# A change to a kernel

A Trainium2 kernel in Tile. Each change is traced through the code before it is run; then its result is given, and at the end why.

## The inputs

From the reference program:

~~~python
D_MODEL = 1024
BATCH = 1
SEQ = 512
DEPTH = 1
HEAD_DIM = 64
N_ATTN_HEADS = 8
N_DELTA_HEADS = 8
ATTN_WIDTH = N_ATTN_HEADS * HEAD_DIM
DELTA_WIDTH = N_DELTA_HEADS * HEAD_DIM
MIX_WIDTH = ATTN_WIDTH + DELTA_WIDTH
DILATED_BRANCHES = ((128, 1), (512, 4), (2048, 16))
PAD_UNIT = 2048
N_BUCKETS = 32
MAX_DISTANCE = 2048
CONV_WIDTH = 4
CHUNK = 64
D_FF = (8 * D_MODEL + 3 * 256 - 1) // (3 * 256) * 256
IN_WIDTH = 3 * ATTN_WIDTH + 4 * DELTA_WIDTH + 2 * N_DELTA_HEADS
EPS = 1e-6
NEG_INF = -1e30
DEPTH_2 = 2
A_HEADS = 4
A_DK = 128
A_DV = 128
A_WIDTH = A_HEADS * A_DV
B_HEADS = 4
B_DK = 64
B_DV = 128
B_QK = B_HEADS * B_DK
B_WIDTH = B_HEADS * B_DV
C_HEADS = 4
C_DK = 64
C_DV = 128
C_QK = C_HEADS * C_DK
C_WIDTH = C_HEADS * C_DV
GLA_RANK = 16
GLA_TAU = 16.0
N_BRANCH = 3
N_IN = 5 * A_WIDTH + 2 * B_QK + 2 * B_WIDTH + 2 * C_QK + 2 * C_WIDTH + 2 * GLA_RANK + N_BRANCH * D_MODEL
D_FF_2 = ((8 * D_MODEL + 3 * 256 - 1) // (3 * 256)) * 256
ROPE_BASE = 10000.0
def setup_inputs(seed=0):
    out = dict(first_inputs(seed))
    for name, value in second_inputs(seed + 1).items():
        if name != "x":
            out[name + "_2"] = value
    return out
def setup_inputs(seed=0):
    import zlib
    import numpy as np
    out = dict(_drawn_inputs(seed))
    spreads = {}
    factors = {}
    for name, (base, spread) in spreads.items():
        noise = np.random.default_rng([zlib.crc32(name.encode()), seed]).standard_normal(out[name].shape)
        drawn = base * np.exp(spread * noise) if base else spread * noise
        out[name] = __import__('jax').numpy.asarray(drawn.astype(out[name].dtype))
    for name, factor in factors.items():
        out[name] = (out[name] * factor).astype(out[name].dtype)
    return out
~~~

## The kernel

This version passes the check below. Parts that the changes do not touch are left out, as marked.

~~~python
import math
from contextlib import ExitStack
import numpy as np
import concourse.bass as bass
import concourse.tile as tile
from concourse import mybir
F32 = mybir.dt.float32
F32R = mybir.dt.float32r
U8 = mybir.dt.uint8
AF = mybir.ActivationFunctionType
ALU = mybir.AluOpType
P = 128
D = 1024
T = 512
KT = 8
NFF = 22
EPS = 1e-6
FFN_PARTS = ((0, 8), (8, 16), (16, 22))
N_T8 = 14
N_T2 = 8
AHEAD = 300
URGENT = 1000
HALVES = (slice(0, 256), slice(256, 512))
def cap(ap, off, dims):
    return bass.AP(ap.tensor, ap.offset + off, [list(ap.ap[0])] + [list(d) for d in dims])
class Dense:
    def __init__(self, extra=None):
        self.extra = extra
        self.items = []
        self.pos = 0
        self.debt = 0.0
    def add(self, label, cost, fn):
        self.items.append((label, cost, fn))
    def step(self):
        label, cost, fn = self.items[self.pos]
        self.pos += 1
        fn()
        if self.extra:
            self.extra.fill(1.0)
        return label, cost
    def need(self, label):
        names = [i[0] for i in self.items]
        last = max(i for i, n in enumerate(names) if n == label)
        while self.pos <= last:
            self.debt -= self.step()[1]
    def fill(self, us, end=None):
        self.debt = max(self.debt, -20.0) + us
        while self.debt > 0 and self.pos < len(self.items) and self.items[self.pos][0] != end:
            self.debt -= self.step()[1]
    def rest(self):
        while self.pos < len(self.items):
            self.step()
class Net:
    def __init__(self, ctx, tc, A, out, dbg=None):
        self.stages = None
        self.sums = []
        self.tc, self.nc, self.A, self.out, self.dbg = tc, tc.nc, A, out, dbg
        self.cp = ctx.enter_context(tc.tile_pool(name="cp", bufs=1))
        self.wp = ctx.enter_context(tc.tile_pool(name="wp", bufs=2))
        self.tp = ctx.enter_context(tc.tile_pool(name="tp", bufs=1))
        self.pp = ctx.enter_context(tc.tile_pool(name="pp", bufs=1, space=bass.MemoryType.PSUM))
        self.dp = ctx.enter_context(tc.tile_pool(name="dp", bufs=1, space=bass.MemoryType.DRAM))
    def t2(self, name, dt=F32):
        return self.tp.tile([P, T], dt, name=name, tag="t2", bufs=N_T2)
    def t8(self, name, dt=F32):
        return self.tp.tile([P, 4, T], dt, name=name, tag="t8", bufs=N_T8)
    def mm(self, name="mm"):
        return self.pp.tile([P, T], F32, name=name, tag="mm", bufs=3)
    def mx(self, name="mx"):
        return self.pp.tile([P, T], F32, name=name, tag="mx", bufs=5)
    def const(self, key, shape, dt=F32):
        t = self.cp.tile(list(shape), dt, name=key)
        self.nc.sync.dma_start(out=t, in_=self.A[key])
        return t
    def split(self, hi, lo, src):
        self.nc.scalar.copy(out=hi, in_=src)
        self.nc.vector.tensor_tensor(out=lo, in0=src, in1=hi.bitcast(F32), op=ALU.subtract)
    def strip(self, w, kn, n, zero=None, ahead=AHEAD):
        nc = self.nc
        raw = self.wp.tile([P, 1024], F32, name="raw", tag="raw", bufs=2)
        hi = self.wp.tile([P, 1024], F32R, name="whi", tag="whi", bufs=3)
        lo = self.wp.tile([P, 1024], F32R, name="wlo", tag="wlo", bufs=3)
# ... lines 83 to 89 left out
        return (hi[:, : kn * n].rearrange("p (k f) -> p k f", k=kn),
                lo[:, : kn * n].rearrange("p (k f) -> p k f", k=kn))
    def mm3(self, ps, w, a, first, last):
        m = self.nc.tensor.matmul
        m(out=ps, lhsT=w[0], rhs=a[0], start=first, stop=False)
        m(out=ps, lhsT=w[0], rhs=a[1], start=False, stop=False)
        return m(out=ps, lhsT=w[1], rhs=a[0], start=False, stop=last)
    def proj(self, w, act, kn, n=P, zero=None, tag="mm"):
        W = self.strip(w, kn, n, zero)
        ps = (self.mm if tag == "mm" else self.mx)()
        for k in range(kn):
            self.mm3(ps[:n], (W[0][:, k], W[1][:, k]), act(k), k == 0, k == kn - 1)
        return ps
    def pair(self, ws, act, kn, W=None):
        W = W or [self.strip(w, kn, P, ahead=2 * URGENT) for w in ws]
        ps = [self.mm() for _ in W]
# ... lines 106 to 114 left out
        return ps
    def go_on(self, last):
        if self.stages:
            with self.tc.issue_after(last.ins), self.tc.high_priority(offset=URGENT):
                next(self.stages, None)
    def last_pair(self, ws, act, kn, then, norm):
        W = [self.strip(w, kn, P) for w in ws]
        ps = [self.mm() for _ in ws]
# ... lines 123 to 135 left out
    def proj_tok(self, w, act, dst):
        ps = [self.mm(), self.mm()]
        W = [self.strip(w[half * 512:(half + 1) * 512], 4, 256) for half in range(2)]
        m = self.nc.tensor.matmul
        for tt in range(4):
            o = ps[tt // 2][:, (tt % 2) * 256:(tt % 2) * 256 + 256]
            sl = slice(tt * P, tt * P + P)
            for k in range(KT):
                a, (hi, lo) = act(k), W[k // 4]
                m(out=o, lhsT=a[0][:, sl], rhs=hi[:, k % 4], start=k == 0, stop=False)
                m(out=o, lhsT=a[0][:, sl], rhs=lo[:, k % 4], start=False, stop=False)
                m(out=o, lhsT=a[1][:, sl], rhs=hi[:, k % 4], start=False, stop=k == KT - 1)
        for b in range(2):
            dst(b, ps[b].rearrange("p (t f) -> p t f", t=2))
    def hact(self, k):
        return self.h[0][:, k], self.h[1][:, k]
    def setup(self):
        nc, cp, A = self.nc, self.cp, self.A
        self.eps = cp.tile([P, 1], F32, name="eps")
        nc.gpsimd.memset(self.eps, EPS)
        self.one = cp.tile([P, 1], F32, name="one")
        nc.gpsimd.memset(self.one, 1.0)
        self.scr = cp.tile([P, 1], F32, name="scr")
        self.mean = cp.tile([P, 1], F32, name="mean")
        nc.gpsimd.memset(self.mean, 1.0 / D)
        self.mean128 = cp.tile([P, P], F32, name="mean128")
        nc.gpsimd.memset(self.mean128, 1.0 / P)
        crow = self.t2("crow")[:KT, :P]
        nc.sync.dma_start(out=crow, in_=A["c"].rearrange("a (r f) -> (a r) f", f=P))
        self.ident = self.const("c_ident", [P, P])
        self.lm = cp.tile([P, 160], U8, name="lm")
        self.xd = self.dp.tile([2, P, 4 * T], F32, name="xd")
        self.V = [cp.tile([P, n], F32, name=f"V{i}") for i, n in enumerate((P, 104, 104))]
        self.cs = [cp.tile([P, KT], F32, name=f"cs{i}") for i in range(2)]
        ps = self.mx()
        nc.tensor.transpose(out=ps[:, :KT], in_=crow, identity=self.ident[:KT, :KT])
        nc.scalar.activation(out=self.cs[0], in_=ps[:, :KT], func=AF.Silu)
        self.cz = self.t2("cz")[:, :32 * KT]
        nc.gpsimd.memset(self.cz, 0.0)
        nc.vector.tensor_copy(out=cap(self.cz, 0, [[32, KT]]), in_=self.cs[0])
        self.mods = [self.dp.tile([12, T], F32, name=f"mods{i}") for i in range(3)]
        self.mod = [cp.tile([P, 48], F32, name=f"mod{i}") for i in range(3)]
        self.gain = [cp.tile([P, 16], F32, name=f"gain{i}") for i in range(3)]
    def put(self, rows, r0, ap):
        n = ap.shape[0] * (ap.shape[1] // P)
        self.nc.sync.dma_start(out=rows[r0:r0 + n], in_=ap.rearrange("a (r f) -> (a r) f", f=P))
    def load_rows(self):
        nc, A = self.nc, self.A
# ... lines 184 to 198 left out
    def setup2(self):
        nc, cp = self.nc, self.cp
# ... lines 201 to 208 left out
        V = self.V[2]
        lb = cp.tile([P, 4], F32, name="lb")
        olb = cp.tile([P, 4], F32, name="olb")
        e = cp.tile([P, 12], F32, name="lbe")
# ... lines 213 to 226 left out
    def ada(self, li, g, part):
        nc = self.nc
        w = self.A["w_ada"][0] if li == 0 else self.A["w_ada_2"][li - 1]
        cs = self.cs[min(li, 1)]
        if part == 0:
            self.acc = self.wp.tile([P, T], F32, name="acc", tag="acc", bufs=2)
        acc = self.acc
        for k in range(4 * part, 4 * part + 4):
            raw = self.wp.tile([P, T], F32, name="araw", tag="araw", bufs=2)
            nc.sync.dma_start(out=raw, in_=w[k * P:(k + 1) * P, T * g:T * g + T])
            if k == 0:
                nc.vector.tensor_scalar(out=acc, in0=raw, scalar1=cs[:, 0:1], scalar2=None, op0=ALU.mult)
            else:
                nc.vector.scalar_tensor_tensor(out=acc, in0=raw, scalar=cs[:, k:k + 1], in1=acc,
                                               op0=ALU.mult, op1=ALU.add)
        if part:
            self.sums.append((li, g, acc))
        elif self.sums:
            self.ada_sum()
    def ada_sum(self):
        nc = self.nc
        li, g, acc = self.sums.pop()
        ps = self.mx()
        row = self.t2("row")
        nc.tensor.matmul(out=ps[0:1], lhsT=self.one, rhs=acc, start=True, stop=True)
        nc.scalar.copy(out=row[0:1], in_=ps[0:1])
        nc.sync.dma_start(out=self.mods[li][g:g + 1], in_=row[0:1])
    def ada_rows(self, li, g0, g1):
        nc = self.nc
        if self.sums:
            self.ada_sum()
        n = (g1 - g0) * KT
        rows = self.t2("mrow")[:n, :P]
        nc.sync.dma_start(out=rows, in_=self.mods[li][2 * g0:2 * g1].rearrange("a (b f) -> (a b) f", f=P))
        ps = self.mx()
        nc.tensor.transpose(out=ps[:, :n], in_=rows, identity=self.ident[:n, :n])
        cols = slice(g0 * KT, g1 * KT)
        nc.vector.tensor_tensor(out=self.mod[li][:, cols], in0=ps[:, :n], in1=self.V[li][:, cols], op=ALU.add)
        for g in (1, 4):
            if g0 <= g < g1:
                self.ada_gain(li, g, slice(0, KT))
    def ada_gain(self, li, g, sl):
        i = g // 4
        b = lambda t, o: t[:, o + sl.start:o + sl.stop]
        gn = b(self.gain[li], i * KT)
        self.nc.vector.scalar_tensor_tensor(out=gn, in0=b(self.mod[li], g * KT), scalar=1.0, in1=b(self.V[li], 48 + 8 * i),
                                            op0=ALU.add, op1=ALU.mult)
        if li == 1 and g == 1:
            self.nc.vector.tensor_tensor(out=gn, in0=gn, in1=b(self.V[0], 64), op=ALU.mult)
    def ada_first(self):
        nc, A = self.nc, self.A
        v = nc.vector
        V, mod = self.V[0], self.mod[0]
# ... lines 280 to 323 left out
    def new_x(self):
        self.xt = [self.t8("x") for _ in range(2)]
    def x(self, f):
        return self.xt[f // 4][:, f % 4]
    def stash(self):
        for i in range(2):
            self.nc.sync.dma_start(out=self.xd[i], in_=self.xt[i].rearrange("p a b -> p (a b)"))
    def fetch(self):
        self.new_x()
        for i in range(2):
            self.nc.sync.dma_start(out=self.xt[i].rearrange("p a b -> p (a b)"), in_=self.xd[i])
    def stat(self, f, gained=False, sl=slice(0, T)):
        nc = self.nc
        if f == 0:
            self.sq = self.tp.tile([P, T], F32, name="sq", tag="sq", bufs=1)
            if gained:
                self.sqg = self.t8("sqg")[:, 0]
        for tot, sc in ((self.sq, None),) + (((self.sqg, self.V[0][:, 64 + f:65 + f]),) if gained else ()):
            t = tot if f == 0 else self.t2("sqt")
            nc.scalar.activation(out=t[:, sl], in_=self.x(f)[:, sl], func=AF.Square, scale=1.0 if sc is None else sc)
            if f:
                nc.vector.tensor_tensor(out=tot[:, sl], in0=tot[:, sl], in1=t[:, sl], op=ALU.add)
    def rstd(self, tot, lhs):
        nc = self.nc
        ps = self.mx()
        nc.tensor.matmul(out=ps, lhsT=lhs, rhs=tot, start=True, stop=True)
        r = self.t2("rstd")
        nc.scalar.activation(out=r, in_=ps, func=AF.Sqrt, bias=self.eps)
        nc.vector.reciprocal(out=r, in_=r)
        return r
    def means(self, tot, sl):
        n = (sl.stop - sl.start) // P
        ps = self.mx()
        for j in range(n):
            self.nc.tensor.matmul(out=ps[:, j:j + 1], lhsT=tot[:, sl.start + j * P:sl.start + j * P + P], rhs=self.mean,
                                  start=True, stop=True)
        return ps[:, :n]
    def rsqrt(self, out, src):
        self.nc.scalar.activation(out=out, in_=src, func=AF.Sqrt, bias=self.eps)
        self.nc.vector.reciprocal(out=out, in_=out)
    def col(self, n=4):
        return self.tp.tile([P, 4], F32, name="col", tag="col", bufs=4)[:, :n]
    def rcol(self, tot, sl):
        ps = self.means(tot, sl)
        c = self.col(ps.shape[1])
        self.rsqrt(c, ps)
        return c
    def spread(self, c):
        ps = self.mx()
        for j in range(c.shape[1]):
            self.nc.tensor.matmul(out=ps[:, j * P:(j + 1) * P], lhsT=cap(c, j, [[0, P]]), rhs=self.ident, start=True, stop=True)
        return ps[:, :c.shape[1] * P]
    def new_h(self):
        self.h = [self.tp.tile([P, KT, T], F32R, name=n, tag=n, bufs=1) for n in ("hh", "hl")]
    def make_h(self, gain, shift, r, sl=slice(0, T), ks=range(KT)):
        nc, h = self.nc, self.h
        for k in ks:
            t = self.t2("ht")[:, sl]
            nc.vector.scalar_tensor_tensor(out=t, in0=self.x(k)[:, sl], scalar=gain[:, k:k + 1], in1=r,
                                           op0=ALU.mult, op1=ALU.mult)
            nc.scalar.activation(out=h[0][:, k, sl], in_=t, func=AF.Identity, bias=shift[:, k:k + 1])
            nc.vector.scalar_tensor_tensor(out=h[1][:, k, sl], in0=t, scalar=shift[:, k:k + 1],
                                           in1=h[0][:, k, sl].bitcast(F32), op0=ALU.add, op1=ALU.subtract)
    def residual(self, f, ps, g, sl=slice(0, T)):
        self.nc.vector.scalar_tensor_tensor(out=self.x(f)[:, sl], in0=ps[:, sl], scalar=g[:, f:f + 1], in1=self.x(f)[:, sl],
                                            op0=ALU.mult, op1=ALU.add)
    def into_x(self, w, act, kn, gate, norm, gained=False, each=None):
        nc = self.nc
        nc.scalar.activation(out=self.scr, in_=self.one, func=AF.Sqrt)
# ... lines 393 to 397 left out
        def then(i, ps, sl):
            f = KT - 2 + i
            self.residual(f, ps, gate, sl)
            self.stat(f, gained, sl)
            if each:
                each(f, sl)
        self.last_pair([w[:, f * P:(f + 1) * P] for f in (KT - 2, KT - 1)], act, kn, then, norm)
    def norm(self, gain, shift):
        def norm(sl):
            ps = self.means(self.sq, sl)
            yield
            c = self.col(ps.shape[1])
            self.rsqrt(c, ps)
            if sl.start == 0:
                self.new_h()
            self.make_h(gain, shift, self.spread(c), sl)
        return norm
    def ffn(self, li, wg, wu, wd, norm, gained=False, extra=None, each=None):
        nc = self.nc
        extra = extra or Dense()
# ... lines 418 to 442 left out
    def attention_tables(self):
        nc, A = self.nc, self.A
        hot = self.t8("hot").rearrange("p a b -> p (a b)")
        rb, row = hot[:33, 640:648], hot[:8, 1024:1664]
# ... lines 447 to 449 left out
        self.toep = self.dp.tile([8, 640], F32, name="toep")
# ... lines 451 to 456 left out
    def mixer1(self, extra, norm):
        nc, A, V = self.nc, self.A, self.V[0]
        v = nc.vector
        W = A["w_in"][0]
        mask = lambda t: cap(t, 0, [[0, 4], [1, P]])
        four = lambda ap: ap.rearrange("p (t i) -> p t i", t=4)
        back = lambda t: cap(t, P - 1, [[P, 4], [-1, P]])
        consts = self.t2("consts")
        bones, dmask, off, i64 = [consts[:, P * i:P * i + n] for i, n in enumerate((P, P, P, 64))]
        for t, key in ((bones, "c_bones"), (dmask, "c_dmask"), (off, "c_off"), (i64, "c_i64")):
            nc.sync.dma_start(out=t, in_=A[key])
        dng = self.cp.tile([P, 1], F32, name="dng")
        for e in range(2):
            nc.sync.dma_start(out=dng[64 * e:64 * e + 64], in_=A["delta_norm_g"].rearrange("a d -> d a"))
        small = self.cp.tile([P, 16], F32, name="small")
        for i, key in enumerate(("a_log", "dt_bias")):
            nc.sync.dma_start(out=small[:, 8 * i:8 * i + 8], in_=bass.AP(A[key].tensor, A[key].offset, [[0, P], [1, 8]]))
        y = [[self.t8("ya", F32R) for _ in range(2)], None]
        gs = self.dp.tile([8, T], F32, name="gs")
        es = self.dp.tile([8, T], F32, name="es")
        bs = self.dp.tile([8, T], F32, name="bs")
        nts = self.dp.tile([32, P * P], F32, name="nts")
        ys = self.dp.tile([32, P * P], F32, name="ys")
# ... lines 480 to 483 left out
        rt = self.cp.tile([P, 4, 32], F32, name="rt")
        st = {}
        def gates():
# ... lines 487 to 522 left out
            R = self.t2("R")
# ... lines 524 to 545 left out
        def head_rstd(sqs):
# ... lines 547 to 553 left out
            c = self.tp.tile([P, 16], F32, name="hc", tag="hc", bufs=2)
# ... lines 555 to 564 left out
        def delta_norm(t):
            sqs = []
            for j in range(2):
                sqs.append(self.t2("dsq"))
                nc.scalar.activation(out=sqs[j], in_=qkv[j, t], func=AF.Square)
            for j, r in enumerate(head_rstd(sqs)):
                v.scalar_tensor_tensor(out=qkv[j, t], in0=qkv[j, t], scalar=0.125 if j == 0 else 1.0, in1=r,
                                       op0=ALU.mult, op1=ALU.mult)
# ... lines 573 to 611 left out
        def q_decay(t):
            eg = self.t2("eg")
            for e in range(2):
                nc.sync.dma_start(out=eg[64 * e:64 * e + 64],
                                  in_=bass.AP(es.tensor, es.offset + (2 * t + e) * T, [[0, 64], [1, T]]))
            v.tensor_tensor(out=q_all[:, t], in0=q_all[:, t], in1=eg, op=ALU.mult)
            nc.scalar.copy(out=st["egl"][:, t], in_=cap(eg, 63, [[64, 8]]))
        def solve():
            big = self.t8("solve").rearrange("p a b -> p (a b)")
            n, yy = big[:, :1024].rearrange("p (j i) -> p j i", j=32), big[:, 1024:].rearrange("p (j i) -> p j i", j=32)
            bt = self.cp.tile([P, 32], F32, name="bt")
# ... lines 623 to 630 left out
            tmp = self.tp.tile([P, T], F32, name="tmp", tag="sq", bufs=1)
# ... lines 632 to 671 left out
        def chunk(h, c):
            tt, r = c // 2, slice(64 * (c % 2), 64 * (c % 2) + 64)
            wv = st["W"][h // 4].rearrange("p a (h f) -> p a h f", h=4)
            return (wv[r, tt, h % 4, 0:64], wv[r, tt, h % 4, 64:128], kdec[r, tt, 64 * h:64 * h + 64],
                    qkm[h // 4][r, h % 4, P * tt + 64 * (c % 2):P * tt + 64 * (c % 2) + 64])
# ... lines 677 to 694 left out
        def states(fill):
            S = self.t8("S").rearrange("p a (b f) -> p (a b) f", b=2)
# ... lines 697 to 713 left out
        def z_in(t):
            ps = self.proj(W[:, 3072 + P * t:3072 + P * (t + 1)], self.hact, KT)
            if t == 0:
                zs["all"] = self.t8("zs")
            zs[t] = zs["all"][:, t]
            nc.scalar.activation(out=zs[t], in_=ps, func=AF.Silu)
        def delta_out(t):
# ... lines 721 to 723 left out
            S = st["S"]
# ... lines 725 to 744 left out
        qa, ka = {}, {}
        def va_in(half):
            def dst(b, ps):
                nc.scalar.copy(out=va[:, 2 * b:2 * b + 2, half * 256:half * 256 + 256], in_=ps)
            self.proj_tok(W[:, 1024 + 256 * half:1280 + 256 * half], self.hact, dst)
        def qa_in(t):
            ps = self.proj(W[:, P * t:P * t + P], self.hact, KT)
            qa[t] = self.t2("qa")
            nc.scalar.mul(out=back(qa[t]), in_=ps, mul=0.125)
        def ka_in(t):
            ps = self.proj(W[:, 512 + P * t:512 + P * t + P], self.hact, KT)
            ka[t] = self.t2("ka")
            nc.scalar.copy(out=ka[t], in_=ps)
        pv = {}
        def attend(h):
            t, e = h // 2, h % 2
            r = slice(64 * e, 64 * e + 64)
            B = self.t2("B")
            nc.sync.dma_start(out=B, in_=bass.AP(self.toep.tensor, self.toep.offset + h * 640, [[1, P], [1, T]]))
            pr = self.t8("pr")
            sm = self.tp.tile([P, 12], F32, name="sm", tag="sm", bufs=2)
# ... lines 766 to 797 left out
        C = 5.2
# ... lines 799 to 803 left out
        for half in range(2):
# ... lines 805 to 810 left out
        def wo_in(f):
            if f == 0:
                self.fetch()
            ps = self.proj(A["w_out"][0][:T, f * P:(f + 1) * P], lambda k: (y[0][0][:, k], y[0][1][:, k]), 4)
            self.residual(f, ps, self.mod[0][:, 16:24])
        for f in range(KT):
            d.add("wo", C / 2, lambda f=f: wo_in(f))
        st["egl"] = self.cp.tile([P, 4, 8], F32, name="egl")
# ... lines 819 to 835 left out
        d.need("va")
        def att(h, end):
            d.need(f"a{h // 2}")
            a = attend(h)
            next(a)
            d.fill(C, end)
            for _ in a:
                pass
# ... lines 844 to 847 left out
        for _ in steps:
# ... lines 849 to 868 left out
        outs = [delta_out(t) for t in range(4)]
# ... lines 870 to 878 left out
    def dump(self, name, ap):
        if self.dbg and name in self.dbg:
            self.nc.sync.dma_start(out=self.dbg[name], in_=ap)
# ... lines 882 to 895 left out
    def scan(self, R, tot, q, heads, S):
        nc = self.nc
        v = nc.vector
        four = lambda ap: ap.rearrange("p (t i) -> p t i", t=4)
        sizes = [0, 1, 2, 4, 8, 16]
        small, near, sd = {}, {}, {}
        v.tensor_tensor(out=R[:, 0:4:3], in0=cap(q, 0, [[0, 2], [1, T]]), in1=tot[:, 0:2], op=ALU.mult)
        for n, r in heads:
            S[n] = self.t8("S")
        for lv in range(10):
            s = (1 << lv) >> 1
            if 1 <= s <= 16:
# ... lines 908 to 910 left out
            for n, r in heads:
                if s <= 16:
# ... lines 913 to 925 left out
                    if s == 0:
                        sd[n] = self.tp.tile([P, P], F32, name="sd", tag="sd", bufs=2)
                        v.tensor_copy(out=sd[n], in_=ps)
                    else:
                        v.copy_predicated(out=four(sd[n]), mask=cap(self.lm, (lv - 1) * 32, [[0, 4], [1, 32]]), data=ps4)
                    if s == 16:
                        for b in range(4):
                            o = slice(32 * b, 32 * b + 32)
                            nc.scalar.copy(out=cap(S[n][o], 32 * b, [[T + P, 4], [1, 32]]), in_=four(sd[n][o]))
                elif s <= 64:
                    if s == 32:
                        near[n] = self.mx()
                    ps4 = four(near[n])
                    for b in range(P // s):
                        o, i = slice(s * b, s * b + s), s * (b ^ 1)
# ... lines 941 to 944 left out
                    if s == 64:
                        for s2 in (32, 64):
                            for b in range(P // s2):
                                o, i = slice(s2 * b, s2 * b + s2), s2 * (b ^ 1)
                                nc.scalar.copy(out=cap(S[n][o], i, [[T + P, 4], [1, s2]]), in_=ps4[o, :, i:i + s2])
                elif s == 128:
                    ps = self.mx()
                    for j in range(4):
                        i = j ^ 1
                        nc.tensor.matmul(out=ps[:, j * P:(j + 1) * P], lhsT=R[r, 1 + j % 2, j * P:(j + 1) * P],
                                         rhs=R[r, 3 - 3 * (j % 2), i * P:(i + 1) * P], start=True, stop=True)
                    nc.scalar.copy(out=cap(S[n], P, [[2 * T + 2 * P, 2], [T - P, 2], [1, P]]),
                                   in_=ps.rearrange("p (a b i) -> p a b i", a=2, b=2))
                else:
                    for b in range(2):
                        ps = self.mx()
                        for j in range(2):
                            nc.tensor.matmul(out=ps[:, j * 256:(j + 1) * 256],
                                             lhsT=R[r, 1 + b, (2 * b + j) * P:(2 * b + j + 1) * P],
                                             rhs=R[r, 3 - 3 * b, 256 * (1 - b):256 * (2 - b)], start=True, stop=True)
                        nc.scalar.copy(out=cap(S[n], 256 if b == 0 else 2 * T, [[T, 2], [1, 256]]),
                                       in_=ps.rearrange("p (j i) -> p j i", j=2))
            if 1 <= s <= 128:
                nb = T // (2 * s)
                base = 0 if s == 1 else 2 * T + T - 2 * T // s
                half = lambda c: cap(tot, base + c, [[T, 2], [2, nb], [0, s]])
                for row, c in ((2, 1), (0, 0)):
                    o = R[:, row:row + 2].rearrange("p a (b c s) -> p a b c s", c=2, s=s)[:, :, :, c]
                    v.tensor_tensor(out=o, in0=o, in1=half(1 - c), op=ALU.mult)
                if s < 128:
                    w = lambda c: cap(tot, base + c, [[T, 2], [2, nb]])
                    v.tensor_tensor(out=cap(tot, 2 * T + T - T // s, [[T, 2], [1, nb]]), in0=w(0), in1=w(1), op=ALU.mult)
            yield
    def mix(self, vt, hv, S):
        ps = self.mx()
        for j in range(4):
            self.nc.tensor.matmul(out=ps, lhsT=vt[:, j, hv * P:(hv + 1) * P], rhs=S[:, j], start=j == 0, stop=j == 3)
        return ps
    def head_out(self, o, gain, gate, y, h):
        nc = self.nc
        v = nc.vector
        sq = self.t2("hsq")
        nc.scalar.activation(out=sq, in_=o, func=AF.Square)
        r = self.rstd(sq, self.mean128)
        t = self.t2("hy")
        v.scalar_tensor_tensor(out=t, in0=o, scalar=gain, in1=r, op0=ALU.mult, op1=ALU.mult)
        v.tensor_tensor(out=t, in0=t, in1=gate, op=ALU.mult)
        self.split(y[0][:, h], y[1][:, h], t)
    def mixer2(self, l, norm):
        nc, A, V = self.nc, self.A, self.V[1 + l]
        v = nc.vector
        W = A["w_in_2"][l]
        li = 1 + l
        H = self.hact
        st = {}
        d = Dense()
        C = 5.2
        def tok(name, c0, half):
            if half == 0:
                st[name] = self.t8(name)
            def dst(b, ps):
                nc.scalar.copy(out=st[name][:, 2 * b:2 * b + 2, half * 256:half * 256 + 256], in_=ps)
            self.proj_tok(W[:, c0 + 256 * half:c0 + 256 * half + 256], H, dst)
            if name != "bv":
                return
            b = st[name].rearrange("p t (h f) -> p t h f", h=4)[:, :, 2 * half:2 * half + 2]
            m = self.tp.tile([P, 4, 2], F32, name="vm", tag="sm", bufs=2)
            v.tensor_reduce(out=m, in_=b, axis=mybir.AxisListType.X, op=ALU.add)
            v.tensor_scalar(out=m, in0=m, scalar1=1.0 / P, scalar2=None, op0=ALU.mult)
            v.tensor_tensor(out=b, in0=b, in1=cap(m, 0, [[2, 4], [1, 2], [0, P]]), op=ALU.subtract)
        def fm(c0):
            return self.proj(W[:, c0:c0 + P], H, KT)
        def lr_in():
            wal = self.t2("wal")
            nc.gpsimd.memset(wal[:32], 0.0)
            for n in range(2):
                nc.sync.dma_start(out=wal[16 * n:16 * n + 16, 256 * n:256 * n + 256], in_=A["w_alpha_2"][l, n])
            ps = self.proj(W[:, 5632:5664], H, KT, n=32)
            lr = self.t2("lr")
            nc.scalar.copy(out=lr[:32], in_=ps[:32])
            st["wal"], st["lr"] = wal, lr
# ... lines 1026 to 1045 left out
        def c_q(t):
            if t == 0:
                ps, st["c_k"] = self.pair([W[:, 4096:4096 + P], W[:, 4352:4352 + P]], H, KT)
            else:
                ps = fm(4096 + P * t)
            st["cq", t] = self.t2("q")
            nc.scalar.mul(out=st["cq", t], in_=ps, mul=0.125)
        def c_k(t):
            ps = st.pop("c_k") if t == 0 else fm(4352 + P * t)
            st["cz", t] = self.t8("R")
            for row in (1, 2):
                nc.scalar.copy(out=st["cz", t][:, row], in_=ps)
        def a_q(h):
            ps = fm(P * h)
            st["aq", h] = self.t2("q")
            nc.scalar.activation(out=st["aq", h], in_=ps, func=AF.Silu)
        def a_f(h, n):
# ... lines 1063 to 1073 left out
            v.tensor_scalar(out=f, in0=f, scalar1=1e-30, scalar2=None, op0=ALU.max)
        def gate(key, c0, func):
            ps = fm(c0)
            if key[1] == 0:
                st[key[0]] = self.t8("gates")
            g = st[key] = st[key[0]][:, key[1]]
            nc.scalar.activation(out=g, in_=ps, func=func)
        def rope_in(key, c0):
            if "rope" not in st:
                st["rope"] = self.t8("rope")
                nc.sync.dma_start(out=st["rope"][:, 0:2], in_=A["c_rope"].rearrange("a p t -> p a t"))
            ps = fm(c0)
            if "bqk" not in st:
                st["bqk"] = self.t8("bqk")
            a, b = st["bqk"][:, 2 * (key[0] == "bk") + key[1]], self.t2("rb")
            nc.scalar.copy(out=a, in_=ps)
            for i in range(4):
                nc.sync.dma_start(out=b[32 * i:32 * i + 32], in_=a[32 * (i ^ 1):32 * (i ^ 1) + 32])
            v.tensor_tensor(out=a, in0=a, in1=st["rope"][:, 0], op=ALU.mult)
            v.tensor_tensor(out=b, in0=b, in1=st["rope"][:, 1], op=ALU.mult)
            v.tensor_tensor(out=a, in0=a, in1=b, op=ALU.add)
            st[key] = a
        def retention(h):
            t, e = h // 2, h % 2
            if e == 0:
                tab = self.t8("tab").rearrange("p a b -> p (a b)")[:, :1792].rearrange("p (e u) -> p e u", e=2)
                st["tab"] = tab
                nc.sync.dma_start(out=tab, in_=A["c_tab"][2 * t:2 * t + 2].rearrange("h p u -> p h u"))
            S = self.t8("Sb")
            r = slice(64 * e, 64 * e + 64)
            for j in range(4):
                ps = self.mx()
                nc.tensor.matmul(out=ps, lhsT=st["bk", t][r, j * P:(j + 1) * P], rhs=st["bq", t][r], start=True, stop=True)
                v.tensor_tensor(out=S[:, j], in0=ps, in1=st["tab"][:, e, 384 - P * j:896 - P * j], op=ALU.mult)
            return S
        def cin(t):
            d.add(f"c{t}", C, lambda: c_q(t))
            d.add(f"c{t}", C, lambda: c_k(t))
        def ain(h):
            d.add(f"a{h}", C, lambda: a_q(h))
            d.add(f"a{h}", C, lambda: a_f(h, 0))
            d.add(f"a{h}", C, lambda: a_f(h, 1))
        y = {}
        def chain(kind, i, fill, end):
            S = {}
            if kind == "c":
                d.need(f"c{i}")
                heads = [(2 * i + e, slice(64 * e, 64 * e + 64)) for e in range(2)]
            else:
                d.need(f"a{i}")
                heads = [(i, slice(0, P))]
            for _ in self.scan(st[kind + "z", i], st[kind + "w", i], st[kind + "q", i], heads, S):
                d.fill(fill, end)
            d.need(end)
            d.need(kind + "v")
            if kind not in y:
                y[kind] = [self.t8("y", F32R) for _ in range(2)]
            for n, r in heads:
                d.need(f"{kind}g{n}")
                o = self.mix(st[kind + "v"], n, S[n])
                col = (72 if kind == "c" else 64) + n
                self.head_out(o, V[:, col:col + 1], st[kind + "g", n], y[kind], n)
        def merge(kind, x, w, f, first=False, last=False):
            c0 = 5664 + 1024 * x + P * f
            pg = fm(c0)
            sg = self.t2("sg")
            nc.scalar.activation(out=sg, in_=pg, func=AF.Sigmoid)
            pp = self.proj(w[:, f * P:(f + 1) * P], lambda k: (y[kind][0][:, k], y[kind][1][:, k]), 4, tag="mx")
            if first:
                if f % 4 == 0:
                    st["m", f // 4] = self.t8("mg")
                v.tensor_tensor(out=st["m", f // 4][:, f % 4], in0=pp, in1=sg, op=ALU.mult)
                return
            v.tensor_tensor(out=sg, in0=pp, in1=sg, op=ALU.mult)
            m = st["m", f // 4][:, f % 4]
            if not last:
                v.tensor_tensor(out=m, in0=m, in1=sg, op=ALU.add)
                return
            v.tensor_tensor(out=sg, in0=m, in1=sg, op=ALU.add)
            if f % 4 == 0:
                st["mh", f // 4] = [self.t8("mh", F32R) for _ in range(2)]
            mh = st["mh", f // 4]
            self.split(mh[0][:, f % 4], mh[1][:, f % 4], sg)
        def cgate(h):
            d.add(f"cg{h}", C, lambda: gate(("cg", h), 5120 + P * h, AF.Silu))
        def agate(h):
            d.add(f"ag{h}", C, lambda: gate(("ag", h), 2048 + P * h, AF.Sigmoid))
        def merge_c(f):
            d.add("mc", 7.8, lambda: merge("c", 2, A["w_pc_2"][l], f, first=True))
        cin(0)
        d.add("lr", C, lr_in)
        for half in range(2):
# ... lines 1166 to 1169 left out
        cin(1)
        d.add("c1 begin", 0, lambda: None)
        ain(0)
        cgate(2)
        cgate(3)
        for half in range(2):
            d.add("av", 2 * C, lambda half=half: tok("av", 1536, half))
        d.add("c1 end", 0, lambda: None)
        for h in range(4):
            if h < 3:
                ain(h + 1)
            agate(h)
            for f in (2 * h, 2 * h + 1):
                merge_c(f)
            if h == 3:
# ... lines 1185 to 1188 left out
        for half in range(2):
# ... lines 1190 to 1200 left out
        for h in range(4):
            chain("a", h, 4, f"a{h} end")
        d.rest()
        y["b"] = [self.t8("y", F32R) for _ in range(2)]
        for h in range(4):
            S = retention(h)
            o = self.mix(st["bv"], h, S)
            self.head_out(o, V[:, 68 + h:69 + h], st["bg", h], y["b"], h)
        for f in range(KT):
            merge("a", 0, A["w_pa_2"][l], f)
        for f in range(KT):
            merge("b", 1, A["w_pb_2"][l], f, last=True)
        act = lambda k: (st["mh", k // 4][0][:, k % 4], st["mh", k // 4][1][:, k % 4])
        self.fetch()
        self.into_x(A["w_out_2"][l], act, KT, self.mod[li][:, 16:24], norm)
    def final_parts(self):
        nc = self.nc
        V = self.V[1]
# ... lines 1219 to 1249 left out
        ps = [self.means(t, sl) for t in (self.sq, self.sqg)]
# ... lines 1251 to 1262 left out
    def regain(self):
        pr = self.spread(self.r1)
        for f in range(KT):
            self.nc.vector.scalar_tensor_tensor(out=self.x(f), in0=self.x(f), scalar=self.V[0][:, 64 + f:65 + f], in1=pr,
                                                op0=ALU.mult, op1=ALU.mult)
    def ada_list(self, li, groups):
        d = Dense()
        for g in groups:
            for part in range(4):
                d.add("ada", 0.9, lambda g=g, part=part: self.ada(li, 2 * g + part // 2, part % 2))
            if g == 2:
                d.add("gate", 0.9, lambda: self.ada_rows(li, groups[0], 3))
        d.add("ada", 0.9, lambda: self.ada_rows(li, 3, 6))
        return d
    def run(self):
        A = self.A
        self.setup()
        self.load_x()
        r = self.spread(self.rcol(self.sq, slice(0, T)))
        self.attention_tables()
        self.new_h()
        for ks in self.ada_first():
            self.make_h(self.gain[0][:, 0:8], self.mod[0][:, 0:8], r, ks=ks)
        mods = lambda li, i: (self.gain[li][:, 8 * i:8 * i + 8], self.mod[li][:, 24 * i:24 * i + 8])
        self.mixer1(self.ada_list(0, range(2, 6)), self.norm(*mods(0, 1)))
        self.ffn(0, A["w_gate"][0], A["w_up"][0], A["w_down"][0], self.between, gained=True, extra=self.ada_list(1, range(6)))
        each, final = self.final_parts()
        for l in range(2):
            self.mixer2(l, self.norm(*mods(1 + l, 1)))
            wf = A["w_ffn_in_2"][l]
            self.ffn(1 + l, wf[:, :2816], wf[:, 2816:], A["w_ffn_out_2"][l], final if l else self.norm(*mods(2, 0)),
                     extra=None if l else self.ada_list(2, range(6)), each=each if l else None)
        for _ in self.stages:
            pass
# ... lines 1297 to 1328 left out
_INS = ["x", "c", "w_ada", "b_ada", "norm_attn_g", "w_in", "rel_bias", "conv_w", "a_log", "dt_bias", "delta_norm_g",
# ... lines 1330 to 1332 left out
def kernel(**inputs):
# ... lines 1334 to 1337 left out
    for name, a in [(n, inputs[n]) for n in _INS] + list(constants().items()):
        a = np.ascontiguousarray(a)
        arrays[f"in_{name}_dram"] = a
        aps[name] = nc.dram_tensor(f"in_{name}_dram", a.shape, mybir.dt.from_np(a.dtype), kind="ExternalInput").ap()
    out = nc.dram_tensor("out_0_dram", (1, T, D), F32, kind="ExternalOutput").ap()
# ... lines 1343 to 1348 left out
~~~

## The check

Each version is built for the chip and then run in the instruction-level simulator with its race detector on. The run must end, and the outputs must be finite and agree with the reference within bounds. A version can fail by a data race, a semaphore race, a deadlock, NaN or inf, wrong values, a read of memory that it has not written, or a refusal by the build. The simulator fills memory that was never written with NaN and refuses most reads of bytes that still belong to an earlier tile. Tile gives a tile its slot at its first write; tiles of one tag take their slots in the order in which the code first writes them, while other ready work may be reordered; a deadlock over slots is found when the kernel is built. The race detector takes semaphore waits and drains, with what follows from them, as order. Queue order serves between TensorE's matmuls and transposes, except in the row-tile case below; on another engine it does not order a compute instruction's write after an earlier compute instruction's read, whatever the distance. It also counts as data races, when nothing orders them, two engines on one PSUM bank and 32-partition quadrant, reads included; two matmuls from different row tiles of one tiling mode into one bank and quadrant; and two Pool instructions in which different Q7 cores both read or both write the same 16 partitions, the cores being counted from each operand's start partition. A wait on an engine's compute instruction covers its earlier compute instructions. Most reads of SBUF or PSUM bytes last written under another tensor's name are refused, padding included.

## Change 1, to the kernel above

~~~diff
--- before.py
+++ after.py
@@ -158,8 +158,8 @@
         self.scr = cp.tile([P, 1], F32, name="scr")
         self.mean = cp.tile([P, 1], F32, name="mean")
         nc.gpsimd.memset(self.mean, 1.0 / D)
-        self.mean128 = cp.tile([P, P], F32, name="mean128")
-        nc.gpsimd.memset(self.mean128, 1.0 / P)
+        self.mean128 = cp.tile([P, P], F32R, name="mean128")
+        nc.gpsimd.memset(self.mean128.bitcast(F32), 1.0 / P)
         crow = self.t2("crow")[:KT, :P]
         nc.sync.dma_start(out=crow, in_=A["c"].rearrange("a (r f) -> (a r) f", f=P))
         self.ident = self.const("c_ident", [P, P])
@@ -229,6 +229,8 @@
         w = self.A["w_ada"][0] if li == 0 else self.A["w_ada_2"][li - 1]
         cs = self.cs[min(li, 1)]
         if part == 0:
+            if self.sums:
+                self.ada_sum()
             self.acc = self.wp.tile([P, T], F32, name="acc", tag="acc", bufs=2)
         acc = self.acc
         for k in range(4 * part, 4 * part + 4):
@@ -240,16 +242,18 @@
                 nc.vector.scalar_tensor_tensor(out=acc, in0=raw, scalar=cs[:, k:k + 1], in1=acc,
                                                op0=ALU.mult, op1=ALU.add)
         if part:
-            self.sums.append((li, g, acc))
-        elif self.sums:
-            self.ada_sum()
+            hi = self.wp.tile([P, T], F32R, name="acch", tag="araw", bufs=2)
+            lo = self.wp.tile([P, T], F32R, name="accl", tag="acc", bufs=2)
+            self.split(hi, lo, acc)
+            self.sums.append((li, g, hi, lo))
     def ada_sum(self):
         nc = self.nc
-        li, g, acc = self.sums.pop()
+        li, g, hi, lo = self.sums.pop()
         ps = self.mx()
         row = self.t2("row")
-        nc.tensor.matmul(out=ps[0:1], lhsT=self.one, rhs=acc, start=True, stop=True)
-        nc.scalar.copy(out=row[0:1], in_=ps[0:1])
+        nc.tensor.matmul(out=ps[0:1], lhsT=self.mean128[:, 0:1], rhs=hi, start=True, stop=False)
+        nc.tensor.matmul(out=ps[0:1], lhsT=self.mean128[:, 0:1], rhs=lo, start=False, stop=True)
+        nc.scalar.mul(out=row[0:1], in_=ps[0:1], mul=float(P))
         nc.sync.dma_start(out=self.mods[li][g:g + 1], in_=row[0:1])
     def ada_rows(self, li, g0, g1):
         nc = self.nc
@@ -343,10 +347,11 @@
             nc.scalar.activation(out=t[:, sl], in_=self.x(f)[:, sl], func=AF.Square, scale=1.0 if sc is None else sc)
             if f:
                 nc.vector.tensor_tensor(out=tot[:, sl], in0=tot[:, sl], in1=t[:, sl], op=ALU.add)
-    def rstd(self, tot, lhs):
+    def rstd(self, hi, lo):
         nc = self.nc
         ps = self.mx()
-        nc.tensor.matmul(out=ps, lhsT=lhs, rhs=tot, start=True, stop=True)
+        nc.tensor.matmul(out=ps, lhsT=self.mean128, rhs=hi, start=True, stop=False)
+        nc.tensor.matmul(out=ps, lhsT=self.mean128, rhs=lo, start=False, stop=True)
         r = self.t2("rstd")
         nc.scalar.activation(out=r, in_=ps, func=AF.Sqrt, bias=self.eps)
         nc.vector.reciprocal(out=r, in_=r)
@@ -899,9 +904,10 @@
         four = lambda ap: ap.rearrange("p (t i) -> p t i", t=4)
         sizes = [0, 1, 2, 4, 8, 16]
         small, near, sd = {}, {}, {}
+        put = lambda n, o, off, dims, src: self.split(*(cap(a[o], off, dims) for a in S[n]), src)
         v.tensor_tensor(out=R[:, 0:4:3], in0=cap(q, 0, [[0, 2], [1, T]]), in1=tot[:, 0:2], op=ALU.mult)
         for n, r in heads:
-            S[n] = self.t8("S")
+            S[n] = [self.t8("S", F32R) for _ in range(2)]
         for lv in range(10):
             s = (1 << lv) >> 1
             if 1 <= s <= 16:
@@ -931,7 +937,7 @@
                     if s == 16:
                         for b in range(4):
                             o = slice(32 * b, 32 * b + 32)
-                            nc.scalar.copy(out=cap(S[n][o], 32 * b, [[T + P, 4], [1, 32]]), in_=four(sd[n][o]))
+                            put(n, o, 32 * b, [[T + P, 4], [1, 32]], four(sd[n][o]))
                 elif s <= 64:
                     if s == 32:
                         near[n] = self.mx()
@@ -946,15 +952,15 @@
                         for s2 in (32, 64):
                             for b in range(P // s2):
                                 o, i = slice(s2 * b, s2 * b + s2), s2 * (b ^ 1)
-                                nc.scalar.copy(out=cap(S[n][o], i, [[T + P, 4], [1, s2]]), in_=ps4[o, :, i:i + s2])
+                                put(n, o, i, [[T + P, 4], [1, s2]], ps4[o, :, i:i + s2])
                 elif s == 128:
                     ps = self.mx()
                     for j in range(4):
                         i = j ^ 1
                         nc.tensor.matmul(out=ps[:, j * P:(j + 1) * P], lhsT=R[r, 1 + j % 2, j * P:(j + 1) * P],
                                          rhs=R[r, 3 - 3 * (j % 2), i * P:(i + 1) * P], start=True, stop=True)
-                    nc.scalar.copy(out=cap(S[n], P, [[2 * T + 2 * P, 2], [T - P, 2], [1, P]]),
-                                   in_=ps.rearrange("p (a b i) -> p a b i", a=2, b=2))
+                    put(n, slice(0, P), P, [[2 * T + 2 * P, 2], [T - P, 2], [1, P]],
+                        ps.rearrange("p (a b i) -> p a b i", a=2, b=2))
                 else:
                     for b in range(2):
                         ps = self.mx()
@@ -962,8 +968,8 @@
                             nc.tensor.matmul(out=ps[:, j * 256:(j + 1) * 256],
                                              lhsT=R[r, 1 + b, (2 * b + j) * P:(2 * b + j + 1) * P],
                                              rhs=R[r, 3 - 3 * b, 256 * (1 - b):256 * (2 - b)], start=True, stop=True)
-                        nc.scalar.copy(out=cap(S[n], 256 if b == 0 else 2 * T, [[T, 2], [1, 256]]),
-                                       in_=ps.rearrange("p (j i) -> p j i", j=2))
+                        put(n, slice(0, P), 256 if b == 0 else 2 * T, [[T, 2], [1, 256]],
+                            ps.rearrange("p (j i) -> p j i", j=2))
             if 1 <= s <= 128:
                 nb = T // (2 * s)
                 base = 0 if s == 1 else 2 * T + T - 2 * T // s
@@ -977,19 +983,23 @@
             yield
     def mix(self, vt, hv, S):
         ps = self.mx()
+        c = slice(hv * P, (hv + 1) * P)
         for j in range(4):
-            self.nc.tensor.matmul(out=ps, lhsT=vt[:, j, hv * P:(hv + 1) * P], rhs=S[:, j], start=j == 0, stop=j == 3)
+            self.mm3(ps, (vt[0][:, j, c], vt[1][:, j, c]), (S[0][:, j], S[1][:, j]), j == 0, j == 3)
         return ps
     def head_out(self, o, gain, gate, y, h):
         nc = self.nc
         v = nc.vector
-        sq = self.t2("hsq")
+        sq, hi, lo = self.t2("hsq"), self.t2("hsh", F32R), self.t2("hsl", F32R)
         nc.scalar.activation(out=sq, in_=o, func=AF.Square)
-        r = self.rstd(sq, self.mean128)
+        self.split(hi, lo, sq)
+        yield
+        r = self.rstd(hi, lo)
         t = self.t2("hy")
         v.scalar_tensor_tensor(out=t, in0=o, scalar=gain, in1=r, op0=ALU.mult, op1=ALU.mult)
         v.tensor_tensor(out=t, in0=t, in1=gate, op=ALU.mult)
         self.split(y[0][:, h], y[1][:, h], t)
+        yield
     def mixer2(self, l, norm):
         nc, A, V = self.nc, self.A, self.V[1 + l]
         v = nc.vector
@@ -1001,17 +1011,21 @@
         C = 5.2
         def tok(name, c0, half):
             if half == 0:
-                st[name] = self.t8(name)
+                st[name] = [self.t8(name + x, F32R) for x in "hl"]
+            hi, lo = st[name]
+            cols = slice(half * 256, half * 256 + 256)
             def dst(b, ps):
-                nc.scalar.copy(out=st[name][:, 2 * b:2 * b + 2, half * 256:half * 256 + 256], in_=ps)
+                to = [a[:, 2 * b:2 * b + 2, cols] for a in (hi, lo)]
+                if name == "bv":
+                    c = self.t2("bv").rearrange("p (t h f) -> p t h f", t=2, h=2)
+                    nc.scalar.copy(out=c.rearrange("p t h f -> p t (h f)"), in_=ps)
+                    m = self.tp.tile([P, 2, 2], F32, name="vm", tag="sm", bufs=2)
+                    v.tensor_reduce(out=m, in_=c, axis=mybir.AxisListType.X, op=ALU.add)
+                    v.tensor_scalar(out=m, in0=m, scalar1=1.0 / P, scalar2=None, op0=ALU.mult)
+                    v.tensor_tensor(out=c, in0=c, in1=cap(m, 0, [[2, 2], [1, 2], [0, P]]), op=ALU.subtract)
+                    ps = c.rearrange("p t h f -> p t (h f)")
+                self.split(to[0], to[1], ps)
             self.proj_tok(W[:, c0 + 256 * half:c0 + 256 * half + 256], H, dst)
-            if name != "bv":
-                return
-            b = st[name].rearrange("p t (h f) -> p t h f", h=4)[:, :, 2 * half:2 * half + 2]
-            m = self.tp.tile([P, 4, 2], F32, name="vm", tag="sm", bufs=2)
-            v.tensor_reduce(out=m, in_=b, axis=mybir.AxisListType.X, op=ALU.add)
-            v.tensor_scalar(out=m, in0=m, scalar1=1.0 / P, scalar2=None, op0=ALU.mult)
-            v.tensor_tensor(out=b, in0=b, in1=cap(m, 0, [[2, 4], [1, 2], [0, P]]), op=ALU.subtract)
         def fm(c0):
             return self.proj(W[:, c0:c0 + P], H, KT)
         def lr_in():
@@ -1084,27 +1098,30 @@
                 nc.sync.dma_start(out=st["rope"][:, 0:2], in_=A["c_rope"].rearrange("a p t -> p a t"))
             ps = fm(c0)
             if "bqk" not in st:
-                st["bqk"] = self.t8("bqk")
-            a, b = st["bqk"][:, 2 * (key[0] == "bk") + key[1]], self.t2("rb")
+                st["bqk"] = [self.t8("bqk", F32R) for _ in range(2)]
+            a, b = self.t2("ra"), self.t2("rb")
             nc.scalar.copy(out=a, in_=ps)
             for i in range(4):
                 nc.sync.dma_start(out=b[32 * i:32 * i + 32], in_=a[32 * (i ^ 1):32 * (i ^ 1) + 32])
             v.tensor_tensor(out=a, in0=a, in1=st["rope"][:, 0], op=ALU.mult)
             v.tensor_tensor(out=b, in0=b, in1=st["rope"][:, 1], op=ALU.mult)
             v.tensor_tensor(out=a, in0=a, in1=b, op=ALU.add)
-            st[key] = a
+            st[key] = [x[:, 2 * (key[0] == "bk") + key[1]] for x in st["bqk"]]
+            self.split(*st[key], a)
         def retention(h):
             t, e = h // 2, h % 2
             if e == 0:
                 tab = self.t8("tab").rearrange("p a b -> p (a b)")[:, :1792].rearrange("p (e u) -> p e u", e=2)
                 st["tab"] = tab
                 nc.sync.dma_start(out=tab, in_=A["c_tab"][2 * t:2 * t + 2].rearrange("h p u -> p h u"))
-            S = self.t8("Sb")
+            S = [self.t8("Sb", F32R) for _ in range(2)]
             r = slice(64 * e, 64 * e + 64)
             for j in range(4):
                 ps = self.mx()
-                nc.tensor.matmul(out=ps, lhsT=st["bk", t][r, j * P:(j + 1) * P], rhs=st["bq", t][r], start=True, stop=True)
-                v.tensor_tensor(out=S[:, j], in0=ps, in1=st["tab"][:, e, 384 - P * j:896 - P * j], op=ALU.mult)
+                self.mm3(ps, [a[r, j * P:(j + 1) * P] for a in st["bk", t]], [a[r] for a in st["bq", t]], True, True)
+                s = self.t2("s")
+                v.tensor_tensor(out=s, in0=ps, in1=st["tab"][:, e, 384 - P * j:896 - P * j], op=ALU.mult)
+                self.split(S[0][:, j], S[1][:, j], s)
             return S
         def cin(t):
             d.add(f"c{t}", C, lambda: c_q(t))
@@ -1124,15 +1141,21 @@
                 heads = [(i, slice(0, P))]
             for _ in self.scan(st[kind + "z", i], st[kind + "w", i], st[kind + "q", i], heads, S):
                 d.fill(fill, end)
-            d.need(end)
             d.need(kind + "v")
+            for n, r in heads:
+                d.need(f"{kind}g{n}")
+            d.fill(fill, end)
             if kind not in y:
                 y[kind] = [self.t8("y", F32R) for _ in range(2)]
+            outs = []
             for n, r in heads:
-                d.need(f"{kind}g{n}")
                 o = self.mix(st[kind + "v"], n, S[n])
                 col = (72 if kind == "c" else 64) + n
-                self.head_out(o, V[:, col:col + 1], st[kind + "g", n], y[kind], n)
+                outs.append(self.head_out(o, V[:, col:col + 1], st[kind + "g", n], y[kind], n))
+                next(outs[-1])
+            d.fill(fill, end)
+            for o in outs:
+                next(o)
         def merge(kind, x, w, f, first=False, last=False):
             c0 = 5664 + 1024 * x + P * f
             pg = fm(c0)
@@ -1172,13 +1195,14 @@
         ain(0)
         cgate(2)
         cgate(3)
+        for h in range(4):
+            agate(h)
+        d.add("c1 end", 0, lambda: None)
         for half in range(2):
             d.add("av", 2 * C, lambda half=half: tok("av", 1536, half))
-        d.add("c1 end", 0, lambda: None)
         for h in range(4):
             if h < 3:
                 ain(h + 1)
-            agate(h)
             for f in (2 * h, 2 * h + 1):
                 merge_c(f)
             if h == 3:
@@ -1202,12 +1226,16 @@
             chain("a", h, 4, f"a{h} end")
         d.rest()
         y["b"] = [self.t8("y", F32R) for _ in range(2)]
+        mid = lambda f: merge("a", 0, A["w_pa_2"][l], f)
+        S = retention(0)
         for h in range(4):
-            S = retention(h)
-            o = self.mix(st["bv"], h, S)
-            self.head_out(o, V[:, 68 + h:69 + h], st["bg", h], y["b"], h)
-        for f in range(KT):
-            merge("a", 0, A["w_pa_2"][l], f)
+            mid(2 * h)
+            o = self.head_out(self.mix(st["bv"], h, S), V[:, 68 + h:69 + h], st["bg", h], y["b"], h)
+            next(o)
+            if h < 3:
+                S = retention(h + 1)
+            mid(2 * h + 1)
+            next(o)
         for f in range(KT):
             merge("b", 1, A["w_pb_2"][l], f, last=True)
         act = lambda k: (st["mh", k // 4][0][:, k % 4], st["mh", k // 4][1][:, k % 4])
~~~

### Trace

1. Hunks in order.
 - setup: `mean128` becomes F32R, memset through `bitcast(F32)`; same bytes.
 - ada: `ada_sum` moves before the new `acc`; `hi` goes on tag "araw" (2), `lo` on "acc" (2).
 - ada_sum: two F32R matmuls into `ps[0:1]`, scaled by 128.
 - rstd: two accumulating matmuls.
 - scan: S is a hi/lo pair on "t8"; `put` splits with `cap` patterns.
 - mix: `mm3` on pairs.
 - head_out: a generator; three t2 tiles, two F32R.
 - tok: pairs, with the bv mean taken per PSUM half in a t2 tile.
 - rope_in: t2 `ra`, paired `bqk`.
 - retention: paired `Sb`, t2 `s`.
 - chain: `need(end)` gone, two fills added, outputs in two phases.
 - item list: `agate` earlier, "av" after "c1 end".
 - tail: retention interleaved with `merge("a")`.

2. Is `mean128` written properly? `nc.gpsimd.memset(self.mean128.bitcast(F32), 1.0 / P)` covers all 128 columns under the same tensor. 1/128 is a power of two, so F32R loses nothing. Whether the builder insists that an F32R operand be produced as F32R cannot be settled from the printed lines; it stays an open risk. Printed readers are `rstd` and `ada_sum`, both with F32R partners.

3. ada slots. For g: `acc` takes slot 0 of "acc". At part 1, raws k=4..7 rotate "araw", then `hi` takes one of its two and `lo` slot 1 of "acc". The split reads acc, after which slot 0 is free. Next part 0: `ada_sum()` comes first, its matmuls read hi and lo, then the new acc takes slot 0 and the raws rotate. At the following part 1 `lo` needs slot 1, freed by the earlier sum. `ada_rows` calls `ada_sum` when `sums` is not empty, so the last group is summed before `mods` is read. Part 1 always follows part 0, so `sums` holds at most one tuple of four, matching the unpack. No cycle.

4. ada_sum values: sum(hi)/128 + sum(lo)/128, times 128. The first matmul has start=True, the second start=False on the same columns, so it accumulates. Output partition 0 only, read at partition 0 only. Correct.

5. scan `put`. For s=16, b=1: o=32:64, offset 32, dims [[640,4],[1,32]]; source `four(sd[n][o])` is [32,4,32]; shapes match. VectorE reads sd and hi, both starting at partition 32, one quadrant. For s2=32 and 64 the source is PSUM and hi is SBUF: one PSUM input, legal. For s=128 offsets are 128, 512, 1408, 1792: S[0,128:], S[1,0:], S[2,384:], S[3,256:]. For 256: rows 0-1 columns 256-511, rows 2-3 columns 0-255. With the 32-diagonals and the 32/64 cross blocks, every byte of both hi and lo is written before mix reads it.

6. Can ScalarE and VectorE meet on a PSUM bank in `split`? The subtract reads hi, so it waits for its own copy. The next b's copy could overlap the earlier subtract on one bank; Tile serializes same-bank pairs of engines within a tensor. No race follows.

7. `mix`: `mm3` gives vh·Sh, vh·Sl, vl·Sh; start only at j=0, stop only at j=3. The dropped lo·lo term is tiny. `retention`: K=64 slices, all three matmuls in one row tile per bank; e=0 and e=1 use separate `mx` tiles. `S[:, j]` is filled for j=0..3 by split from `s`.

8. tok for bv: c is [P,2,2,128] of 512 elements. The reduce gives [P,2,2]; the cap [[2,2],[1,2],[0,128]] matches it. Each head's 128 features lie wholly within one 256-column half, so the mean is complete. The hi/lo destination is [P,2,256]. In rope_in, DMA reads of `a` precede the in-place multiply, tracked by Tile.

9. Generators: `head_out` yields twice and each caller advances exactly twice, so there is no StopIteration. `fill` stops at label `end` without running it; each chain a looks for a different end and passes over the one before; `d.rest()` finishes. "av" and "ag" are needed before use, while gates are first allocated at ag0.

10. t8 against 14 slots, counting a gate input as R plus one decay tile (partly left out).
 - c0: cv 2, cg 1, two inputs 4, S 4, y 2 = 13.
 - c1: cv 2, cg 1, input 2, S 4, y 2, a0 2, ag 1 = 14. Placing "av" after "c1 end" keeps its two out.
 - a1: yc 2, a1 2, ag 1, S 2, av 2, a2 2, mg 1, ya 2 = 14.
 - a2: the same with mg 2 = 15. Is this a deadlock?

11. In a2 the fifteenth is `mg1`, first written in merge_c(4). S for a2 was tagged earlier and so was a3. mg1 waits for R and tot of a2, which the scan frees. The scan's remaining printed work asks for no t8, only `mx`: merges 4 and 5 hold two pp banks, `near` one, leaving two of five. Other ready work may pass the blocked multiply. Once the scan ends two slots free up, so it is a delay, not a cycle.

12. Tail: ya 2, mg 2, bqk 2, bv 2, bg 1, tab 1, S 2, yb 2 = 14. `mix(h)` is emitted before `retention(h + 1)`, so the old S frees first. tab of t=1 follows the last read of tab 0. In merge b, ya is gone before `mh` needs four. b items placed in the a3 fill are left out; waiting there would end with R, tot, S and av released by scan and mix, neither of which needs a new t8.

13. t2 against 8: chain c holds hi/lo for two heads, 4, across the fill; even with wal, lr and cq still held, 7. A further temp gets the eighth; a second waits for the rstd matmuls, which need only `mx` and their ready hi/lo. `mx` then holds two o tiles, leaving three. It closes unless left-out temps tie in.

14. Order and accuracy: no hand-made semaphores. Removing `need(end)` only shifts dense items. SBUF size does not grow, as all new tiles use existing slots.

15. Weighing: no certain fault. Remaining risks are slot pressure with left-out allocations and a builder rule on F32R producers or M=1 operands, about which the Trainium skill does not say. The riskiest access is the first write of `mg1` in chain a2; it closes because the scan frees `st["az", 2]` and its decay tile without another t8. A pass is expected.

Verdict before the run: it passes the check (chance of passing: 71 in 100).

### Result

The version passed the check.

## Why change 1 passed

A near version was refused by the build:

~~~text
AssertionError: memset: ap has dtype dt.float32r, which MEMSET cannot write (the compiler back end fails NEFF generation with NCC_IXCG864, an ISA check); memset a float32 bitcast of the access pattern instead, ap.bitcast(dt.float32), which fills it with the constant's float32 bits (a float32r matmul truncates the low 12 mantissa bits of whatever the tile holds)
  line 1381, in kernel: Net(ctx, tc, aps, out).run()
  line 1315, in run: self.setup()
  line 162, in setup: nc.gpsimd.memset(self.mean128, 1.0 / P)
~~~

From that version to this one (the hunks that bear on the fault; 15 others are left out):

~~~diff
--- before.py
+++ after.py
@@ -160,5 +160,5 @@
         nc.gpsimd.memset(self.mean, 1.0 / D)
         self.mean128 = cp.tile([P, P], F32R, name="mean128")
-        nc.gpsimd.memset(self.mean128, 1.0 / P)
+        nc.gpsimd.memset(self.mean128.bitcast(F32), 1.0 / P)
         crow = self.t2("crow")[:KT, :P]
         nc.sync.dma_start(out=crow, in_=A["c"].rearrange("a (r f) -> (a r) f", f=P))
~~~

The easiest place to break the build is the first instruction that fills the float32r constant. `mean128` is now an F32R tile, and it is filled through `nc.gpsimd.memset(self.mean128.bitcast(F32), 1.0 / P)`. The near version wrote `nc.gpsimd.memset(self.mean128, 1.0 / P)` and was refused at that very line in `setup`. The message gives the rule: MEMSET cannot write dt.float32r, and the back end would fail NEFF generation with NCC_IXCG864. The bitcast leaves the tile and its 128 × 128 elements alone and changes only the dtype that the memset writes.

The message adds that a float32r matmul truncates the low 12 mantissa bits. 1/128 is a power of two with a zero mantissa, so `rstd` and `ada_sum` get it exactly. The factor `mul=float(P)` then turns the mean back into the sum.

The near build stopped in `setup`, so its run says nothing about its other differences, which are not printed here. In the passing version, the separate `accl`, the paired S tiles and the two-step `head_out` are supported by its own run. The pass settles nothing about the chip beyond that.

The trace in hindsight. The forecast was right. Step 2 left the build risk open: it quoted the bitcast memset and the exact 1/128, but not that MEMSET refuses float32r. Step 12 has one false clause: it says that neither scan nor mix needs a new t8, but `scan` itself allocates `S[n]` as two t8 tiles, first written at `s == 16`. Step 15 repeats this for chain a2 with "without another t8", which holds only if S already has its slots. The offsets 128, 512, 1408 and 1792 and the slot sums 13, 14, 14, 15 and 14 recount correctly.

Steps 10 and 11 rest on left-out lines. "S for a2 was tagged earlier" is unproven: S gets its slots at its first write, at `s == 16`, after five fills of 4. From zero debt, three items of 5.2 and then `merge_c(4)` start by the fourth fill, ahead of S. The starting debt is not printed. Step 13 guesses its other t2 tenants too.

The result settles the doubts about slots, F32R producers and the one-column lhsT for the build and simulator.

To carry over. When a tile becomes float32r, check every instruction that writes it, a memset first: MEMSET cannot write float32r, so memset a float32 bitcast instead, and for an exact value the constant must survive the loss of its low 12 mantissa bits.
